# A change to a kernel

A Trainium2 kernel in Tile. Each change is traced through the code before it is run; then its result is given, and at the end why.

## The inputs

From the reference program:

~~~python
D_MODEL = 2048
BATCH = 1
SEQ = 256
DEPTH = 1
CTX_LEN = 256
GRID_W = 64
MIX_W = 2 * D_MODEL
SSD_W = MIX_W // 2
SSD_HEADS = 32
SSD_HEAD_DIM = SSD_W // SSD_HEADS
SSD_GROUPS = 8
SSD_STATE = 128
SSD_CHUNK = 128
CONV_W = 5
MLP_W = MIX_W - SSD_W
MLP_GROUPS = 16
MLP_GROUP_DIM = MLP_W // MLP_GROUPS
MLP_CHUNK = 128
GN = SSD_GROUPS * SSD_STATE
XBC_W = SSD_W + 2 * GN
DT_W = 2 * SSD_HEADS
IN_W = XBC_W + DT_W + SSD_W + 3 * MLP_W
EPS = 1e-6
kernel_name = "hybrid_ssd_chunkmlp_prefix_dit"
_drawn_inputs = setup_inputs
def setup_inputs(seed: int = 0) -> dict:
    key = jax.random.key(seed)
    ks = jax.random.split(key, 20)
    D = D_MODEL
    nrm = jax.random.normal
    x = nrm(ks[0], (BATCH, SEQ, D), jnp.float32)
    c = nrm(ks[1], (BATCH, D), jnp.float32)
    ctx = nrm(ks[2], (BATCH, CTX_LEN, D), jnp.float32)
    c_ctx = nrm(ks[3], (D,), jnp.float32)
    w_ada = nrm(ks[4], (DEPTH, D, 3 * D), jnp.float32) * (0.5 * D ** -0.5)
    b_ada = 0.01 * nrm(ks[5], (DEPTH, 3 * D), jnp.float32)
    g_pre = 1.0 + 0.05 * nrm(ks[6], (DEPTH, D), jnp.float32)
    g_post = 1.0 + 0.05 * nrm(ks[7], (DEPTH, D), jnp.float32)
    w_in = nrm(ks[8], (DEPTH, D, IN_W), jnp.float32) * D ** -0.5
    conv_w = nrm(ks[9], (DEPTH, CONV_W, XBC_W), jnp.float32) * CONV_W ** -0.5
    conv_b = 0.01 * nrm(ks[10], (DEPTH, XBC_W), jnp.float32)
    u_dt = jax.random.uniform(ks[11], (DEPTH, 2, SSD_HEADS), jnp.float32)
    dt0 = jnp.exp(u_dt * (np.log(0.1) - np.log(0.001)) + np.log(0.001))
    dt_bias = dt0 + jnp.log(-jnp.expm1(-dt0))
    a_log = jnp.log(jax.random.uniform(ks[12], (DEPTH, 2, SSD_HEADS), jnp.float32, 1.0, 16.0))
    d_skip = 1.0 + 0.1 * nrm(ks[13], (DEPTH, SSD_HEADS), jnp.float32)
    g_ssd = 1.0 + 0.05 * nrm(ks[14], (DEPTH, SSD_W), jnp.float32)
    g_v = 1.0 + 0.05 * nrm(ks[15], (DEPTH, MLP_W), jnp.float32)
    w_s = nrm(ks[16], (DEPTH, MLP_GROUPS, MLP_CHUNK, MLP_CHUNK), jnp.float32) * (0.5 * MLP_CHUNK ** -0.5)
    b_s = 1.0 + 0.05 * nrm(ks[17], (DEPTH, MLP_GROUPS, MLP_CHUNK), jnp.float32)
    g_mlp = 1.0 + 0.05 * nrm(ks[18], (DEPTH, MLP_W), jnp.float32)
    w_out = nrm(ks[19], (DEPTH, MIX_W, D), jnp.float32) * MIX_W ** -0.5
    return {"x": x, "c": c, "ctx": ctx, "c_ctx": c_ctx, "w_ada": w_ada, "b_ada": b_ada,
            "g_pre": g_pre, "g_post": g_post, "w_in": w_in, "conv_w": conv_w, "conv_b": conv_b,
            "dt_bias": dt_bias, "a_log": a_log, "d_skip": d_skip, "g_ssd": g_ssd, "g_v": g_v,
            "w_s": w_s, "b_s": b_s, "g_mlp": g_mlp, "w_out": w_out}
def setup_inputs(seed=0):
    import zlib
    import numpy as np
    out = dict(_drawn_inputs(seed))
    spreads = {}
    factors = {'ctx': 5.583,
     'c_ctx': 5.269,
     'b_ada': 4.933,
     'g_post': 3.74,
     'conv_b': 8.0,
     'd_skip': 5.914,
     'g_ssd': 5.385,
     'g_v': 8.0,
     'b_s': 6.198,
     'g_mlp': 5.461}
    for name, (base, spread) in spreads.items():
        noise = np.random.default_rng([zlib.crc32(name.encode()), seed]).standard_normal(out[name].shape)
        drawn = base * np.exp(spread * noise) if base else spread * noise
        out[name] = __import__('jax').numpy.asarray(drawn.astype(out[name].dtype))
    for name, factor in factors.items():
        out[name] = (out[name] * factor).astype(out[name].dtype)
    return out
~~~

## The kernel

This version passes the check below. Parts that the changes do not touch are left out, as marked.

~~~python
from contextlib import ExitStack
import concourse.bass as bass
import concourse.tile as tile
from concourse import mybir
from concourse.masks import make_identity
from concourse._compat import with_exitstack
F32 = mybir.dt.float32
F32R = mybir.dt.float32r
BF16 = mybir.dt.bfloat16
AF = mybir.ActivationFunctionType
ALU = mybir.AluOpType
PSUM = bass.MemoryType.PSUM
P = 128
D = 2048
KT = D // P
TOK = 512
EPS = 1e-6
NGRP = 8
FIRST = (0, 1, 2, 3, 12, 13, 15)
REST = tuple(i for i in range(32) if i not in FIRST)
NST = len(FIRST)
WST = 64 + NST * P
WH = 64 + 3 * P
NSING = 4
LAST = (-1, 4, 5, 0, 1, 2, 3, 6)
WSSD = (0, 1, 2, 3, 4, 12, 5, 6, 13, 7, 8, 14, 9, 10, 15, 11)
C_BADA, C_GPRE, C_GSSD, C_GMLP, C_BS, C_CW, C_CB, NPC = 0, 48, 64, 80, 96, 112, 272, 304
def _tile_order():
    order = []
    for g in range(NGRP):
        order += [2 * g, 2 * g + 1, 16 + g, 24 + g]
    return order
# ... lines 33 to 52 left out
):
    nc = tc.nc
    ORDER = _tile_order()
    def mkpool(**kw):
        return tc.tile_pool(reuse_waits="tile", **kw)
# ... lines 58 to 60 left out
    def load_raw(src, name):
        raw = wp["raw"].tile([P, 2048], F32, tag="raw", name=name)
        nc.sync.dma_start(raw, src)
        return raw
    def split(raw, n, name):
        hi = wp["spl"].tile([P, n], F32R, tag="hi", name=f"hi_{name}")
        lo = wp["spl"].tile([P, n], F32R, tag="lo", name=f"lo_{name}")
        nc.scalar.copy(hi, raw)
        nc.vector.tensor_tensor(lo, raw, hi.bitcast(F32), op=ALU.subtract)
        return hi, lo
    ypad = ctx.enter_context(mkpool(name="ypad", bufs=1, side="right"))
    ypad.tile([P, 120], F32, name="ypad")
    ypool = ctx.enter_context(mkpool(name="ypool", bufs=1, side="right"))
    y = ypool.tile([P, 2, D], F32, tag="big16", name="y")
# ... lines 75 to 81 left out
    pc = cpool.tile([P, NPC], F32, name="pc")
    nc.scalar.dma_start(pc, pcols)
    dtc = stp.tile([P, 64], F32, name="dtc")
    ident = cpool.tile([P, P], F32, name="ident")
    make_identity(nc, ident)
    ones = cpool.tile([P, P], F32, name="ones")
    nc.vector.memset(ones, 1.0)
    def tri(pool, name, sgn, strict):
        t = pool.tile([P, P], F32, name=name)
        nc.gpsimd.memset(t, 1.0)
        nc.gpsimd.affine_select(
            out=t, in_=t, pattern=[[sgn, P]], compare_op=ALU.is_gt if strict else ALU.is_ge,
            fill=0.0, base=0, channel_multiplier=-sgn,
        )
        return t
# ... lines 97 to 100 left out
    dsk = cpool.tile([P, 32], F32, name="dsk")
    hb = stp.tile([P, KT, 2], F32, name="hb")
    ha = stp.tile([P, KT, 2], F32, name="ha")
    bsc1 = stp.tile([P, KT], F32, name="bsc1")
    nc.vector.scalar_tensor_tensor(bsc1, pc[:, C_BADA + 16 : C_BADA + 32], 1.0, pc[:, C_GPRE : C_GPRE + 16],
                                   op0=ALU.add, op1=ALU.mult)
    gate = cpool.tile([P, 48], F32, name="gate")
    nc.gpsimd.memset(gate, 0.0)
    cpool.tile([P, 64], F32, name="cpad")
    hhi = [hpool.tile([P, TOK], F32R, name=f"hhi{k}") for k in range(KT)]
    hlo = [hpool.tile([P, TOK], F32R, name=f"hlo{k}") for k in range(KT)]
    def mm3(ps, whi, wlo, k, start, stop, lat_only=False):
        s = slice(256, 512) if lat_only else slice(0, 512)
        nc.tensor.matmul(ps, lhsT=whi, rhs=hhi[k][:, s], start=start, stop=False)
        nc.tensor.matmul(ps, lhsT=whi, rhs=hlo[k][:, s], start=False, stop=False)
        nc.tensor.matmul(ps, lhsT=wlo, rhs=hhi[k][:, s], start=False, stop=stop)
    def bc(ap, axis, n):
        u = ap.unsqueeze(axis)
        shp = list(u.shape)
        shp[axis] = n
        return u.to_broadcast(shp)
    def yseg(j):
        return y[:, j // 4, (j % 4) * 512 : (j % 4 + 1) * 512]
    zq = (yseg(2), yseg(3), yseg(7)[:, 0:256])
    zdt = yseg(1)
    slot = (1, 2, 0, 3)
# ... lines 127 to 129 left out
    at = y[:, 0, 256:512].rearrange("p (t h) -> p t h", t=4)
    fold = yseg(7)[:, 256:320]
    A = yseg(7)[:, 320:384]
# ... lines 133 to 135 left out
    def spt(shape, name):
        return sps.tile(shape, F32, tag="s", name=name)
    xT = stx.tile([P, KT, TOK], F32, name="xT")
    epsc = stp.tile([P, 1], F32, name="epsc")
    nc.vector.memset(epsc, EPS)
    sc = stp.tile([P, KT, 32], F32, name="sc")
    nc.vector.memset(sc, 0.0)
    sc2 = stp.tile([P, KT, 2], F32, name="sc2")
    nc.sync.dma_start(sc2, ccols)
    sel = stp.tile([P, 4, 32], F32, name="sel")
    nc.vector.tensor_reduce(sel[:, 0], ident.rearrange("p (g m) -> p m g", g=4), axis=mybir.AxisListType.X, op=ALU.add)
    nc.vector.tensor_copy(sel[:, 1:4], bc(sel[:, 0], 1, 3))
    ada_raw = {}
    UNITS = [(kt,) for kt in range(NSING)] + [(m, m + 1) for m in range(NSING, KT, 2)]
    def ada_place(ci):
        if ci < 2 * NSING:
            return ci // 2, 64, 8 * (ci % 2), 8
        return (ci - 2 * NSING) // 4 + NSING, 128, 4 * (ci % 4), 4
    def ada_load(*cs):
        for ci in cs:
            ada_raw[ci] = load_raw(wada[ci], f"ada_{ci}")
    ada_ps = {}
    def ada_rows(c):
        u, k0 = c // 2, 8 * (c % 2)
        if k0 == 0:
            ada_ps[u] = spt([P, 512], f"psada{u}")
        ps = ada_ps[u]
        raw = ada_raw.pop(c)
        for kk in range(8):
            g = kk % 4
            nc.tensor.matmul(ps[32 * g : 32 * g + 32, 0:256], lhsT=sc[:, k0 + kk, :], rhs=raw[:, kk * 256 : (kk + 1) * 256],
                             start=k0 == 0 and kk < 4, stop=k0 > 0 and kk >= 4)
    def ada_keep(u):
        cp = st2.tile([P, 256], F32, tag="cp", name=f"adac{u}")
        nc.vector.tensor_copy(cp, ada_ps[u][:, 0:256])
        ada_ps[u] = cp, ada_ps[u][:, 256:260]
    def ada_sum(u):
        cp, pt = ada_ps[u]
        for q in range(2):
            nc.tensor.matmul(pt[:, 2 * q : 2 * q + 2], lhsT=cp[:, q * P : (q + 1) * P], rhs=sel[:, 0, 0:2],
                             start=True, stop=True)
    def ada_one(u):
        pt = ada_ps.pop(u)[1]
        nc.scalar.activation(ha[:, u, :], pt[:, 0:2], AF.Identity, bias=bsc1[:, u : u + 1],
                             scale=pc[:, C_GPRE + u : C_GPRE + u + 1])
        nc.scalar.activation(hb[:, u, :], pt[:, 2:4], AF.Identity, bias=pc[:, C_BADA + u : C_BADA + u + 1])
    def ada_mm(ci):
        u, n, k0, nk = ada_place(ci)
        if k0 == 0:
            ada_ps[u] = spt([P, 512], f"psada{u}")
        ps = ada_ps[u]
        raw = ada_raw.pop(ci)
        for kk in range(nk):
            k = k0 + kk
            for g in range(4):
                o = (kk * 4 + g) * n
                nc.tensor.matmul(ps[32 * g : 32 * g + 32, 0:n], lhsT=sc[:, k, :], rhs=raw[:, o : o + n],
                                 start=k == 0, stop=k == KT - 1)
    def ada_fin(u):
        ps = ada_ps.pop(u)
        n = 64 * len(UNITS[u])
        ada_ps[u] = tr = st2.tile([P, 128], F32, tag="row", name=f"adat{u}")
        nc.vector.transpose(tr[:, 0:n], ps[:, 0:n])
        ada_ab(u, 0)
    def ada_ab(u, q):
        kt, tr = UNITS[u][q], ada_ps[u]
        nc.scalar.activation(ha[:, kt, :], tr[:, 64 * q : 64 * q + 2], AF.Identity, bias=bsc1[:, kt : kt + 1],
                             scale=pc[:, C_GPRE + kt : C_GPRE + kt + 1])
        nc.scalar.activation(hb[:, kt, :], tr[:, 64 * q + 32 : 64 * q + 34], AF.Identity,
                             bias=pc[:, C_BADA + kt : C_BADA + kt + 1])
    ET = mybir.EngineType
# ... lines 207 to 209 left out
    def wst_load(kt):
        w = st3.tile([P, WST], F32, tag="wst", name=f"wst{kt}")
        nc.sync.dma_start(w, wst[kt])
        wraw[kt] = w
# ... lines 214 to 216 left out
    def ada_load2(c):
        ada_raw[c] = raw = wp["raw"].tile([P, 2048], F32, tag="raw", name=f"ada_{c}")
        for hf in range(2):
            nc.sync.dma_start(raw[:, hf * 1024 : (hf + 1) * 1024], wada[c][:, hf * 1024 : (hf + 1) * 1024])
    ada_load2(1)
    wraw[0] = st3.tile([P, WST], F32, tag="wst", name="wst0")
# ... lines 223 to 231 left out
    def warm(*ns):
        for n in ns:
            nc.tensor.matmul(psw[:, 0:n], lhsT=ones, rhs=ones[:, 0:1].to_broadcast([P, n]), start=True, stop=True)
    warm(512, 512, 512, 512)
    pss = spt([P, TOK], "pss")
# ... lines 237 to 251 left out
    nc.tensor.matmul(psb, lhsT=sel.rearrange("p g m -> p (g m)"), rhs=ss4.rearrange("p (b i) -> p b i", i=32)[:, :, 0],
                     start=True, stop=True)
    rc = stp.tile([P, KT], F32, name="rc")
    nc.scalar.activation(rc, psb, AF.Sqrt, bias=epsc, scale=1.0 / D)
    nc.vector.reciprocal(rc, rc)
    nc.vector.tensor_copy(ss4.rearrange("p (b i) -> p b i", i=32), bc(rc, 2, 32))
    nc.vector.transpose(rb, ss4)
    ada_mm(0)
# ... lines 260 to 263 left out
    for i in range(6):
        psx.append(spt([P, 512], f"psx{i}") if i < 4 else acp.tile([P, 512], F32, tag="acc", name=f"psx{i}"))
# ... lines 266 to 268 left out
    def split_hi(kt, a=0, b=WST):
        if a == 0:
            sp0[kt] = (wp["spl"].tile([P, WST + 64], F32R, tag="hi", name=f"hi_st{kt}"),
                       wp["spl"].tile([P, WST - 64], F32R, tag="lo", name=f"lo_st{kt}"))
        nc.scalar.copy(sp0[kt][0][:, 64 + a : 64 + b], wraw[kt][:, a:b])
    def split_dt(kt):
        hi = sp0[kt][0]
        nc.vector.tensor_tensor(hi[:, 0:64], wraw[kt][:, 0:64], hi[:, 64:P].bitcast(F32), op=ALU.subtract)
    def split_lo(kt, a=64, b=WST):
        hi, lo = sp0[kt]
        nc.vector.tensor_tensor(lo[:, a - 64 : b - 64], wraw[kt][:, a:b], hi[:, 64 + a : 64 + b].bitcast(F32), op=ALU.subtract)
    def make_h(kt):
        sl = (slice(256, 512), slice(0, 256))
        for v, s in enumerate(sl):
            nc.vector.scalar_tensor_tensor(xT[:, kt, s], xT[:, kt, s], ha[:, kt, v : v + 1], rb[:, s],
                                           op0=ALU.mult, op1=ALU.mult)
        for v, s in enumerate(sl):
            nc.scalar.activation(hhi[kt][:, s], xT[:, kt, s], AF.Identity, bias=hb[:, kt, v : v + 1])
        for v, s in enumerate(sl):
            nc.vector.scalar_tensor_tensor(hlo[kt][:, s], xT[:, kt, s], hb[:, kt, v : v + 1],
                                           hhi[kt][:, s].bitcast(F32), op0=ALU.add, op1=ALU.subtract)
    def dt_tok():
        nc.scalar.copy(zdt, psdt)
        ps = spt([P, 4, 64], "pstok")
        for t in range(4):
            nc.tensor.matmul(ps[:, slot[t], :], lhsT=zdt[:, t * P : (t + 1) * P], rhs=fold, start=True, stop=True)
        nc.vector.tensor_tensor(zt.rearrange("p (t h) -> p t h", t=4), ps, bc(dtc, 1, 4), op=ALU.add)
    def row_steps(kt):
        m = [("m", i) for i in range(-1, NST)]
# ... lines 298 to 304 left out
        s_ = [("c", n), ("d", n), ("l", n)]
        a = [("a", c) for c in range(2 * kt + 2, min(2 * kt + 6, 2 * KT))] if n >= NSING and kt % 2 else []
        f = [("f", (n - NSING) // 2 + NSING)] if kt % 2 else []
        f2 = [("f2", (n - NSING) // 2 + NSING)] if kt % 2 else []
# ... lines 309 to 323 left out
    STEPS = {"a": ada_mm, "f": ada_fin, "f2": lambda u: ada_ab(u, 1), "r": ada_rows, "k": ada_keep, "g": ada_sum, "o": ada_one,
             "h": make_h, "c": split_hi, "d": split_dt, "l": split_lo,
             "l1": lambda n: split_lo(n, 64, WH), "l2": lambda n: split_lo(n, WH)}
    def dt_mm(kt, low):
        nc.tensor.matmul(psdt, lhsT=sp0[kt][0][:, 0:P], rhs=(hhi, hlo)[low][kt], start=kt == 0 and not low,
                         stop=kt == KT - 1 and bool(low))
    def step(kt, what, i):
        if what in STEPS:
# ... lines 332 to 336 left out
        elif i < 0:
            dt_mm(kt, 0)
            if kt == KT - 1:
                dt_mm(kt, 1)
        elif i == 0 and kt < KT - 1:
            whi, wlo = sp0[kt]
            nc.tensor.matmul(psx[0], lhsT=whi[:, P : 2 * P], rhs=hhi[kt], start=kt == 0, stop=False)
# ... lines 344 to 346 left out
        else:
            whi, wlo = sp0[kt]
            mm3(psx[i], whi[:, (i + 1) * P : (i + 2) * P], wlo[:, i * P : (i + 1) * P], kt,
                kt == 0 and i < 6, kt == KT - 1 and i != 3, ORDER[FIRST[i]] >= 24)
    split_hi(0, 0, WH)
    ada_fin(0)
# ... lines 353 to 374 left out
    drp = ctx.enter_context(mkpool(name="drp", bufs=1, space=bass.MemoryType.DRAM))
    cv1 = cvs.enter_context(mkpool(name="cv1", bufs=1))
    cv2 = cvs.enter_context(mkpool(name="cv2", bufs=2))
    cv3 = cvs.enter_context(mkpool(name="cv3", bufs=3))
    stream = [wxbc[i] for i in range(len(REST))] + [wlat[i] for i in range(64)]
    stream += [wout[16 + j] for j in range(16)] + [wout[j] for j in WSSD]
    hold = {2 * (len(stream) - 16 + n) + hf: 4 * (j - 12) + 2 * hf
            for n, j in enumerate(WSSD) if j >= 12 for hf in range(2)}
    raws, halves = {}, {}
    pos = [0, 0]
    def load_to(n):
        while pos[0] < min(n, len(stream)):
            raws[pos[0]] = load_raw(stream[pos[0]], f"w{pos[0]}")
            pos[0] += 1
    def raw_half(u):
        load_to(u // 2 + 3)
        return raws[u // 2][:, (u % 2) * 1024 : (u % 2 + 1) * 1024]
    def split_hi(u):
        raw = raw_half(u)
        hi = wp["spl"].tile([P, 1024], F32R, tag="hi", name=f"hi_w{u}")
        nc.scalar.copy(hi, raw)
        halves[u] = (hi, None)
    def split_lo(u):
        hi = halves[u][0]
        lo = wp["spl"].tile([P, 1024], F32R, tag="lo", name=f"lo_w{u}")
        nc.vector.tensor_tensor(lo, raw_half(u), hi.bitcast(F32), op=ALU.subtract)
        halves[u] = (hi, lo)
    def split_to(n):
        while pos[1] < min(n, 2 * len(stream)):
            u = pos[1]
            raw = raw_half(u)
            if u in hold:
                for q in range(2):
                    rq, t = raw[:, q * 512 : (q + 1) * 512], hold[u] + q
                    nc.scalar.copy(hhi[t], rq)
                    nc.vector.tensor_tensor(hlo[t], rq, hhi[t].bitcast(F32), op=ALU.subtract)
            else:
                halves[u] = split(raw, 1024, f"w{u}")
            pos[1] += 1
    def half(u):
        if pos[1]:
            split_to(u + 4)
        else:
            later(0.1, lambda: split_hi(u + 3))
            later(1.4, lambda: split_lo(u + 3))
        return halves.pop(u)
    queue = []
    now = [0.0]
    seq = [0]
    def later(dt, fn):
        queue.append((now[0] + dt, seq[0], fn))
        seq[0] += 1
    def pump(dt=0.0, flush=False):
        now[0] += dt
        while True:
            due = [q for q in queue if flush or q[0] <= now[0]]
            if not due:
                return
            q = min(due)
            queue.remove(q)
            q[2]()
    done = {}
    def conv_tile(i, src, d0, ds):
# ... lines 438 to 442 left out
        T = {}
        def tap0():
            if ch < 16:
                o = cv3.tile([P, n], F32, tag="xs", name=f"xbc{i}")
            else:
                o = cv2.tile([P, n], F32, tag="cs" if lat else "bs", name=f"xbc{i}")
            nc.scalar.activation(o, src, AF.Identity, bias=pc[:, C_CB + i : C_CB + i + 1], scale=cw[:, 2:3])
            T["o"] = o
        def taps():
# ... lines 452 to 454 left out
            for k in (0, 1, 3, 4):
                s = k - 2
                parts = [(o4, src4, 64)]
                if not lat:
                    parts.append((o[:, 0:256], src[:, 0:256], 256))
                for (a, z, w) in parts:
                    o0, o1 = max(0, -s), w - max(0, s)
                    ao = a[..., o0:o1]
                    zi = z[..., o0 + s : o1 + s]
                    nc.vector.scalar_tensor_tensor(ao, zi, cw[:, k : k + 1], ao, op0=ALU.mult, op1=ALU.add)
        def silu():
            nc.scalar.activation(T["o"], T["o"], AF.Silu)
            done[i] = T["o"]
        later(d0, tap0)
        later(d0 + 0.9, taps)
        later(d0 + ds, silu)
    dtt = cv1.tile([P, 4, 64], F32, name="dtt")
    ed = cv1.tile([P, 384], F32, name="ed")
    acol = yseg(7)[:, 384:512].rearrange("p (a h) -> p a h", a=4)
    arow = yseg(6)[0:32].rearrange("p (a q) -> p a q", a=4)
    acs = drp.tile([32, 4 * P], F32, name="acs")
    eu = ed.rearrange("p (u h) -> p u h", h=32)
    def wctx(t, d):
        return eu[:, 4 + t if d == 0 else t]
    def wlt(d):
        return eu[:, 3 - d]
    eac = ed[:, 192:320].rearrange("p (c d h) -> p c d h", c=2, d=2)
    eat = ed[:, 320:384].rearrange("p (d h) -> p d h", d=2)
    def dt_all():
# ... lines 484 to 499 left out
        nc.vector.scalar_tensor_tensor(dtt.rearrange("p t h -> p (t h)"), zt, 0.0, pl, op0=ALU.max, op1=ALU.add)
        nc.vector.scalar_tensor_tensor(at, dtt, -1.0, bc(A, 1, 4), op0=ALU.mult, op1=ALU.mult)
        split_lo(2)
    def dt_decay():
# ... lines 504 to 513 left out
        ]
        for n, (m, dst, src) in enumerate(terms):
            nc.tensor.matmul(pu[:, dst, :], lhsT=m, rhs=a8[:, src, :], start=n == 0, stop=n == len(terms) - 1)
        nc.scalar.activation(ed, psd, AF.Exp)
    def dt_weights():
        d8 = dtt.rearrange("p t (d h) -> p (t d) h", d=2)
        nc.vector.tensor_tensor(eu[:, 0:3], eu[:, 0:3], d8[:, 3:8:2], op=ALU.mult)
        nc.vector.tensor_tensor(eu[:, 3:6], eu[:, 3:6], d8[:, 0:5:2], op=ALU.mult)
    def dt_rows():
        psa = spt([32, 4, P], "psa")
        for d in range(2):
            for c in range(2):
                nc.tensor.matmul(psa[:, d * 2 + c, :], lhsT=at[:, 3 * c, d * 32 : (d + 1) * 32],
                                 rhs=tri_le if d == 0 else tri_ge, start=True, stop=True)
        nc.scalar.copy(arow, psa)
    def dt_out():
        nc.gpsimd.dma_start(acs, arow.rearrange("h a q -> h (a q)"))
        row_load(0)
    def dt_cols():
        pst = spt([P, 4, 32], "pst")
        for a in range(4):
            nc.tensor.transpose(pst[:, a, :], arow[:, a, :], ident[0:32, 0:32])
        nc.scalar.mul(acol, pst, -1.0)
    rows_ = {}
    def row_load(g):
        if g >= NGRP:
            return
        R = cv1.tile([P, 4, 2, 2, P], F32, tag="R", name=f"R{g}")
        nc.gpsimd.dma_start(R.rearrange("p h d c q -> p (h d c q)"),
                            acs[4 * g : 4 * g + 4, :].rearrange("h x -> (h x)").unsqueeze(0).partition_broadcast(P))
        rows_[g] = R
    gs_ = {}
    def hp(ap):
        return ap.rearrange("p (h q) -> p h q", h=4)
    def ssd_x(g, xi):
        S = gs_.setdefault(g, {})
        if xi == 0:
            S["xk"] = cv2.tile([P, 4, 256], F32, tag="xk", name=f"xk{g}")
        xk = S["xk"]
        xt = done.pop(4 * g + xi)
        p = spt([P, 4, P], f"ptx{g}{xi}")
        for t in range(4):
            nc.tensor.transpose(p[:, t, :], xt[:, t * P : (t + 1) * P], ident)
        S["ptx", xi] = p
    def ssd_xc(g, xi):
        nc.scalar.copy(gs_[g]["xk"][:, :, xi * P : (xi + 1) * P], gs_[g]["ptx", xi])
    def ssd_w(g):
        S = gs_[g]
        xk, h4 = S["xk"], slice(4 * g, 4 * g + 4)
        xw = cv1.tile([P, 2, 2, 256], F32, tag="xw", name=f"xw{g}")
        for t in range(2):
            for d in range(2):
                nc.gpsimd.tensor_tensor(hp(xw[:, t, d, :]), hp(xk[:, t, :]), bc(wctx(t, d)[:, h4], 2, 64), op=ALU.mult)
        xl = cv1.tile([P, 2, 256], F32, tag="xl", name=f"xl{g}")
        for d in range(2):
            nc.gpsimd.tensor_tensor(hp(xl[:, d, :]), hp(xk[:, 2 + d, :]), bc(wlt(d)[:, h4], 2, 64), op=ALU.mult)
        S["xw"], S["xl"] = xw, xl
    def ssd_b(g):
        bt = done[4 * g + 2]
        bk = cv1.tile([P, 4, P], F32, tag="bk", name=f"bk{g}")
        p = spt([P, 4, P], f"ptb{g}")
        for t in range(4):
            nc.tensor.transpose(p[:, t, :], bt[:, t * P : (t + 1) * P], ident)
        S = gs_.setdefault(g, {})
        S["bk"], S["ptb"] = bk, p
    def ssd_bc(g):
        nc.scalar.copy(gs_[g]["bk"], gs_[g]["ptb"])
    def ssd_d(g, c, h2):
        R = rows_[g]
        for h in (h2, h2 + 1):
            for d in range(2):
                nc.scalar.activation(R[:, h, d, c, :], R[:, h, d, c, :], AF.Identity,
                                     bias=acol[:, 2 * d + c, 4 * g + h : 4 * g + h + 1])
    def ssd_min(g, c):
        R = rows_[g]
        if c == 0:
            gs_.setdefault(g, {})["E"] = cv1.tile([P, 2, 4, P], F32, tag="E", name=f"E{g}")
        nc.vector.tensor_tensor(gs_[g]["E"][:, c], R[:, :, 0, c, :], R[:, :, 1, c, :], op=ALU.min)
        if c == 1:
            row_load(g + 1)
    def ssd_e(g):
        E = gs_[g]["E"]
        nc.scalar.activation(E, E, AF.Exp)
    def plan_d(d0, g, step):
        if g < NGRP:
            for n in range(4):
                later(d0 + n * step, lambda n=n: ssd_d(g, n // 2, 2 * (n % 2)))
    def plan_e(d0, g):
        if g < NGRP:
            later(d0, lambda: ssd_min(g, 0))
            later(d0 + 0.7, lambda: ssd_min(g, 1))
            later(d0 + 2, lambda: ssd_e(g))
    def ssd_cb(g):
        S = gs_[g]
        bt, ct = done[4 * g + 2], done[4 * g + 3]
        pcb = spt([P, 2, P], f"pcb{g}")
        for c in range(2):
            nc.tensor.matmul(pcb[:, c, :], lhsT=bt[:, 256 + c * P : 384 + c * P], rhs=ct[:, c * P : (c + 1) * P],
                             start=True, stop=True)
        S["pcb"] = pcb
    def ssd_cbm(g):
        S = gs_[g]
        cbf = cv1.tile([P, 2, P], F32, tag="cbf", name=f"cbf{g}")
        cbb = cv1.tile([P, 2, P], F32, tag="cbb", name=f"cbb{g}")
        nc.vector.tensor_tensor(cbb, S["pcb"], bc(tri_ge, 1, 2), op=ALU.mult)
        nc.vector.tensor_tensor(cbf, S["pcb"], bc(tri_le, 1, 2), op=ALU.mult)
        S["cbf"], S["cbb"] = cbf, cbb
    def ssd_states(g):
        S = gs_[g]
        bk, xw, xl = S["bk"], S["xw"], S["xl"]
        psc = spt([P, 2, 256], f"psc{g}")
        for t in range(2):
            nc.tensor.matmul(psc, lhsT=bk[:, t, :], rhs=xw[:, t], start=t == 0, stop=t == 1)
        psl = spt([P, 2, 256], f"psl{g}")
        for d in range(2):
            nc.tensor.matmul(psl[:, d, :], lhsT=bk[:, 2 + d, :], rhs=xl[:, d, :], start=True, stop=True)
        S["psc"], S["psl"] = psc, psl
    def ssd_hc(g):
        S = gs_[g]
        S["hs"] = cv1.tile([P, 2, 2, 256], F32, tag="hs", name=f"hs{g}")
        nc.scalar.copy(S["hs"].rearrange("p c d x -> p (c d) x")[:, 0:4:3, :], S["psc"])
    def ssd_hd(g):
        hs, h4 = gs_[g]["hs"], slice(4 * g, 4 * g + 4)
        for d in range(2):
            c = 1 - d
            nc.gpsimd.tensor_tensor(hp(hs[:, c, d, :]), hp(hs[:, 1 - c, d, :]), bc(eat[:, d, h4], 2, 64), op=ALU.mult)
    def ssd_hl(g):
        S = gs_[g]
        for d in range(2):
            hd = S["hs"][:, 1 - d, d, :]
            nc.vector.tensor_tensor(hd, S["psl"][:, d, :], hd, op=ALU.add)
    def ssd_mb(g, c):
        S = gs_[g]
        M = cv1.tile([P, 4, P], F32, tag="M", name=f"M{g}{c}")
        nc.gpsimd.tensor_tensor(M, bc(S["cbb"][:, c, :], 1, 4),
                                bc(dtt[:, 3 * c, 32 + 4 * g : 36 + 4 * g], 2, P), op=ALU.mult)
        S["M"] = M
    def ssd_m(g, c):
        S = gs_[g]
        E, M = S["E"], S["M"]
        for h in range(4):
            nc.vector.scalar_tensor_tensor(M[:, h, :], S["cbf"][:, c, :], dtt[:, 3 * c, 4 * g + h : 4 * g + h + 1],
                                           M[:, h, :], op0=ALU.mult, op1=ALU.add)
        nc.vector.tensor_tensor(E[:, c], M, E[:, c], op=ALU.mult)
    def yg(g, c):
        return y[:, c, g * 256 : (g + 1) * 256]
    def ssd_sk(g):
        for c in range(2):
            nc.gpsimd.tensor_tensor(hp(yg(g, c)), hp(gs_[g]["xk"][:, 2 + c, :]), bc(dsk[:, 4 * g : 4 * g + 4], 2, 64),
                                    op=ALU.mult)
    def ssd_o(g):
        S = gs_[g]
        ct, hs = done[4 * g + 3], S["hs"]
        S["pso"] = [spt([P, 2, 256], f"pso{g}{c}") for c in range(2)]
        for c in range(2):
            nc.tensor.matmul(S["pso"][c], lhsT=ct[:, c * P : (c + 1) * P], rhs=hs[:, c], start=True, stop=True)
    def ssd_yo(g, c):
        S = gs_[g]
        h4 = slice(4 * g, 4 * g + 4)
        yo = cv1.tile([P, 2, 256], F32, tag=f"yo{c}", name=f"yo{g}{c}")
        nc.vector.tensor_tensor(yo.rearrange("p d (h q) -> p d h q", h=4),
                                S["pso"][c].rearrange("p d (h q) -> p d h q", h=4),
                                bc(eac[:, c, :, h4], 3, 64), op=ALU.mult)
        S["yo", c] = yo
    def ssd_ya(g, c):
        yo = gs_[g]["yo", c]
        for d in range(2):
            nc.gpsimd.tensor_tensor(yg(g, c), yg(g, c), yo[:, d, :], op=ALU.add)
    def ssd_yd(g):
        S = gs_[g]
        E, xk = S["E"], S["xk"]
        ps = spt([P, 2, 2, P], f"psy{g}")
        for c in range(2):
            for q in range(2):
                for hh in range(2):
                    h = 2 * q + hh
                    nc.tensor.matmul(ps[64 * hh : 64 * hh + 64, c, q, :], lhsT=xk[:, 2 + c, h * 64 : (h + 1) * 64],
                                     rhs=E[:, c, h, :], start=True, stop=True)
        S["psy"] = ps
    def ssd_yc(g):
        S = gs_[g]
        S["yc"] = cv1.tile([P, 2, 2, P], F32, tag="M", name=f"yc{g}")
        nc.scalar.copy(S["yc"], S["psy"])
    def ssd_yt(g):
        S = gs_[g]
        S["pty"] = spt([P, 2, 2, P], f"pty{g}")
        for c in range(2):
            for q in range(2):
                nc.tensor.transpose(S["pty"][:, c, q, :], S["yc"][:, c, q, :], ident)
    def ssd_yf(g):
        ya = y[:, :, g * 256 : (g + 1) * 256]
        nc.vector.tensor_tensor(ya, ya, gs_[g]["pty"].rearrange("p c q k -> p c (q k)"), op=ALU.add)
    def plan_tile(i, src, d0=0.0, ds=5.2, tx=7.0, tw=1.5, late=0.0, td=0.0):
        g, r = divmod(i, 4)
        conv_tile(i, src, d0, ds)
        if r < 2:
            later(d0 + tx, lambda: ssd_x(g, r))
            later(d0 + tx + 0.7, lambda: ssd_xc(g, r))
        if r == 1:
            later(d0 + tx + tw, lambda: ssd_w(g))
            later(d0 + tx + tw + 3, lambda: ssd_sk(g))
        if r == 2:
            later(d0 + tx, lambda: ssd_b(g))
            later(d0 + tx + 0.7, lambda: ssd_bc(g))
        if r == 3:
            d0 += late
            for t, fn in [(6, ssd_cb), (6, ssd_states), (6.9, ssd_cbm), (7.6, lambda g: ssd_mb(g, 0)), (8, ssd_hc),
                          (8.7, ssd_hd), (9.4, ssd_hl), (9.5, lambda g: ssd_m(g, 0)), (11.2, lambda g: ssd_mb(g, 1)),
                          (12, ssd_o), (12.2, lambda g: ssd_m(g, 1)), (13.9, lambda g: ssd_yo(g, 0)),
                          (14.5, lambda g: ssd_yo(g, 1)), (14.7, lambda g: ssd_ya(g, 0)), (15.3, lambda g: ssd_ya(g, 1)),
                          (16 + td, ssd_yd), (16.9 + td, ssd_yc),
                          (18.6 + td, ssd_yt), (19.3 + td, ssd_yf)]:
                later(d0 + t, lambda fn=fn: fn(g))
            plan_d(d0 + 11, g + 1, 1.5)
            plan_e(d0 + 17, g + 1)
    dt_all()
    later(7.5, dt_rows)
    later(8, dt_decay)
    later(8.1, dt_out)
    later(9, dt_weights)
    later(9.2, dt_cols)
    later(2.5, lambda: nc.scalar.copy(zq[2], psx[6]))
    plan_tile(0, psx[0], 5, ds=7.5, tx=9.5)
    plan_tile(1, psx[1], 12.5, ds=8.5, tx=12.3)
    plan_tile(2, psx[2], 23.5, ds=7.5, tx=11.5)
    plan_tile(3, psx[3], 29, ds=5, late=2)
    plan_d(17, 0, 1.3)
    plan_e(22.5, 0)
    plan_tile(12, zq[0], 70, ds=7, tx=9)
    plan_tile(13, zq[1], 80, ds=7, tx=12.5)
    for n, i in enumerate(REST):
        lat = ORDER[i] >= 24
        ps = acp.tile([P, 256 if lat else 512], F32, tag="acc", name=f"psx{i}")
        for hf in range(2):
            whi, wlo = half(2 * n + hf)
            for kk in range(8):
                k = 8 * hf + kk
                w = slice(kk * P, (kk + 1) * P)
                mm3(ps, whi[:, w], wlo[:, w], k, k == 0, k == KT - 1, lat)
                if kk % 2:
                    pump(0.65 if lat else 1.3)
        if i < 8:
            plan_tile(i, ps, ds=7, tx=11.5 if i == 4 else 9, tw=12, late=10)
        else:
            plan_tile(i, ps, td=1.3 if i < 12 else 0)
        if i == 14:
            plan_tile(15, zq[2], 8, late=10)
    ssq = cpool.tile([P, 3, 2, 4], F32, name="ssq")
    rr = cpool.tile([P, 3, 2], F32, name="rr")
    def rms(i):
        nc.vector.tensor_reduce(rr[:, i, :], ssq[:, i], axis=mybir.AxisListType.X, op=ALU.add)
        nc.vector.tensor_scalar(rr[:, i, :], rr[:, i, :], 1.0 / D, EPS, op0=ALU.mult, op1=ALU.add)
        nc.scalar.activation(rr[:, i, :], rr[:, i, :], AF.Sqrt)
        nc.vector.reciprocal(rr[:, i, :], rr[:, i, :])
    lt = ExitStack()
    gs = ExitStack()
    L_ = {}
    def open_lat():
        cvs.close()
        L_["big"] = ctx.enter_context(mkpool(name="big", bufs=2, side="right"))
        L_["lt2"] = lt.enter_context(mkpool(name="lt2", bufs=2))
        gsp = gs.enter_context(mkpool(name="gsp", bufs=1))
        L_["vt"] = L_["big"].tile([P, 2, D], F32, tag="b16", name="vt")
        L_["cb2"] = gsp.tile([P, D], F32, name="cb2")
        L_["junk2"] = gsp.tile([P, D], BF16, name="junk2")
        nc.gpsimd.dma_start(L_["cb2"], crow.partition_broadcast(P))
        nc.scalar.activation(L_["cb2"], L_["cb2"], AF.Silu)
    def gate_tile(j):
        raw = load_raw(wada[2 * KT + j], f"gate{j}")
        nc.vector.scalar_tensor_tensor(L_["junk2"], raw, 1.0, L_["cb2"], op0=ALU.mult, op1=ALU.mult,
                                       accum_out=gate[:, j : j + 1])
    def gate_bcast():
        gs.close()
        gp = ctx.enter_context(mkpool(name="gp", bufs=1, side="right"))
        G = gp.tile([P, D], F32, name="G")
        L_["G"] = G
        nc.gpsimd.dma_start(G, gpost.partition_broadcast(P))
        nc.vector.tensor_tensor(gate[:, 0:16], gate[:, 0:16], pc[:, C_BADA + 32 : C_BADA + 48], op=ALU.add)
        nc.vector.tensor_copy(gate[:, 32:48], gate[:, 0:16])
        gh = gp.tile([48, P], F32R, name="gh")
        gl = gp.tile([48, P], F32R, name="gl")
        g1 = gp.tile([48, P], F32R, name="g1")
        gd = gp.tile([48, 4, P], F32R, name="gd")
        gk = gp.tile([48, KT], F32, name="gk")
        nc.scalar.copy(g1, ones[0:48])
        nc.vector.tensor_tensor(gk, ident[0:48, 0:16], ident[0:48, 32:48], op=ALU.add)
        def rows():
            ps = spt([48, P], "psgt")
            nc.tensor.matmul(ps, lhsT=gate, rhs=ident, start=True, stop=True)
            nc.scalar.copy(gh, ps)
            nc.vector.tensor_tensor(gl, ps, gh.bitcast(F32), op=ALU.subtract)
            nc.vector.tensor_copy(gh[32:48], gl[32:48].bitcast(F32))
        def expand(j):
            nc.vector.tensor_tensor(gd, bc(gh.bitcast(F32), 1, 4), bc(gk[:, 4 * j : 4 * j + 4], 2, P), op=ALU.mult)
        def spread(j):
            p = spt([P, 512], f"pg{j}")
            nc.tensor.matmul(p, lhsT=g1, rhs=gd, start=True, stop=True)
            gb = G[:, j * 512 : (j + 1) * 512]
            nc.vector.tensor_tensor(gb, p, gb, op=ALU.mult)
            if j < 3:
                expand(j + 1)
        later(2, rows)
        later(4, lambda: expand(0))
        for j in range(4):
            later(7 + 3 * j, lambda j=j: spread(j))
    def trans_split(src, j4, pair, gcol, dst_hi, dst_lo, nm):
        p = spt([P, 2, 256], f"pt{nm}{j4}{pair}")
        for jj in range(2):
            j = j4 * 4 + pair * 2 + jj
            for tk in range(2):
                nc.tensor.transpose(p[:, jj, tk * P : (tk + 1) * P], src[:, tk, j * P : (j + 1) * P], ident)
        for jj in range(2):
            j = j4 * 4 + pair * 2 + jj
            gc = pc[:, gcol + j : gcol + j + 1]
            nc.scalar.mul(dst_hi(j), p[:, jj, :], gc)
            nc.vector.scalar_tensor_tensor(dst_lo(j), p[:, jj, :], gc, dst_hi(j).bitcast(F32),
                                           op0=ALU.mult, op1=ALU.subtract)
    def lat_v(j4, pa):
        cols = slice(j4 * 512, (j4 + 1) * 512)
        for tk in range(2):
            nc.scalar.copy(L_["vt"][:, tk, cols], pa[tk])
            sqj = L_["lt2"].tile([P, 512], BF16, tag="sqj", name=f"sqv{j4}{tk}")
            nc.scalar.activation(sqj, pa[tk], AF.Square, accum_out=ssq[:, 0, tk, j4 : j4 + 1])
        if j4 == 3:
            rms(0)
    def lat_vn(j4):
        cols = slice(j4 * 512, (j4 + 1) * 512)
        gvb = L_["lt2"].tile([P, 512], F32, tag="gvb", name=f"gvb{j4}")
        nc.gpsimd.dma_start(gvb, gv[:, cols].partition_broadcast(P))
        ws = L_["lt2"].tile([P, 4, P], F32, tag="ws", name=f"ws{j4}")
        nc.gpsimd.dma_start(ws, wsp[:, 4 * j4 : 4 * j4 + 4, :])
        for tk in range(2):
            vb = L_["vt"][:, tk, cols]
            nc.vector.scalar_tensor_tensor(vb, vb, rr[:, 0, tk : tk + 1], gvb, op0=ALU.mult, op1=ALU.mult)
        L_["ws"] = ws
    def lat_sg(j4):
        ws = L_["ws"]
        L_["sg"] = []
        for tk in range(2):
            p = spt([P, 512], f"psg{j4}{tk}")
            for gi in range(4):
                g = 4 * j4 + gi
                nc.tensor.matmul(p[:, gi * P : (gi + 1) * P], lhsT=ws[:, gi, :],
                                 rhs=L_["vt"][:, tk, g * P : (g + 1) * P], start=True, stop=True)
            L_["sg"].append(p)
    def lat_u(j4, pa):
        for tk in range(2):
            ub = L_["lt2"].tile([P, 512], F32, tag="uz", name=f"ub{j4}{tk}")
            nc.scalar.copy(ub, pa[tk])
            p = L_["sg"][tk]
            for gi in range(4):
                g = 4 * j4 + gi
                s = slice(gi * P, (gi + 1) * P)
                nc.vector.scalar_tensor_tensor(L_["vt"][:, tk, g * P : (g + 1) * P], p[:, s],
                                               pc[:, C_BS + g : C_BS + g + 1], ub[:, s], op0=ALU.add, op1=ALU.mult)
    def lat_z(kind, j4, pa):
        src = L_["vt"] if kind == 2 else y
        cols = slice(j4 * 512, (j4 + 1) * 512)
        if kind == 3 and j4 == 0:
            L_["yah"] = L_["big"].tile([P, KT, 256], F32R, tag="b16", name="yah")
            L_["yal"] = L_["big"].tile([P, KT, 256], F32R, tag="b16", name="yal")
        for tk in range(2):
            sz = L_["lt2"].tile([P, 512], F32, tag="uz", name=f"sz{kind}{j4}{tk}")
# ... lines 877 to 879 left out
            sqj = L_["lt2"].tile([P, 512], BF16, tag="sqj", name=f"sq{kind}{j4}{tk}")
# ... lines 881 to 883 left out
    def lat_t(kind, j4, pair):
        if kind == 2:
            trans_split(L_["vt"], j4, pair, C_GMLP, lambda j: hhi[j][:, 0:256], lambda j: hlo[j][:, 0:256], "m")
        else:
            yah, yal = L_["yah"], L_["yal"]
            trans_split(y, j4, pair, C_GSSD, lambda j: yah[:, j, :], lambda j: yal[:, j, :], "a")
    base = 2 * len(REST)
    for blk in range(16):
        kind, j4 = divmod(blk, 4)
        if blk == 0:
            pa = [acp.tile([P, 512], F32, tag="acc", name="pa00"), spt([P, 512], "pa01")]
        elif blk % 2 == 0:
            pa = [acp.tile([P, 512], F32, tag="acc", name=f"pa{blk}{tk}") for tk in range(2)]
        else:
            pa = [spt([P, 512], f"pa{blk}{tk}") for tk in range(2)]
        if kind == 1:
            later(3 if j4 == 0 else 0, lambda j4=j4: lat_vn(j4))
            later(10, lambda j4=j4: lat_sg(j4))
        for u in range(8):
            whi, wlo = half(base + blk * 8 + u)
            for kk in range(2):
# ... lines 905 to 911 left out
                pump(1.3)
            if blk == 0 and u == 7:
                pump(flush=True)
                man.close()
                pos[1] = max(halves) + 1
                open_lat()
            if 1 <= blk < 9 and u % 4 == 1:
                gate_tile((blk - 1) * 2 + u // 4)
        if kind == 0:
            later(0, lambda j4=j4, pa=pa: lat_v(j4, pa))
        elif kind == 1:
            later(0, lambda j4=j4, pa=pa: lat_u(j4, pa))
        else:
            later(0, lambda kind=kind, j4=j4, pa=pa: lat_z(kind, j4, pa))
            for pair in range(2):
                later(5.6 + 2 * pair, lambda kind=kind, j4=j4, pair=pair: lat_t(kind, j4, pair))
        if blk == 9:
            later(3, gate_bcast)
    base += 128
    pump(flush=True)
    lt.close()
    op1 = ctx.enter_context(mkpool(name="op1", bufs=1))
    op2 = ctx.enter_context(mkpool(name="op2", bufs=2))
    G, yah, yal = L_["G"], L_["yah"], L_["yal"]
    ob = ypool.tile([P, 2, D], F32, tag="big16", name="ob")
    oss = op1.tile([P, 2, 5], F32, name="oss")
    ro = op1.tile([P, 2], F32, name="ro")
    def oproj(hf, banks, order):
        live = {}
        for (j, tk, b) in order:
# ... lines 942 to 951 left out
            nc.tensor.matmul(p, lhsT=yh[:, t], rhs=wlo[:, w], start=False, stop=False)
            nc.tensor.matmul(p, lhsT=yl[:, t], rhs=whi[:, w], start=False, stop=hf == 0 and j == 15)
    def ofinish(tk, b, c0=0, n=512, own=None):
        t = slice(tk * P, (tk + 1) * P)
        p = bk1[tk * 4 + b][:, c0 : c0 + n] if own is None else own
        for j in range(12, 16):
            wh, wl = (h[4 * (j - 12) + b][:, c0 : c0 + n] for h in (hhi, hlo))
            nc.tensor.matmul(p, lhsT=yah[:, j, t], rhs=wh, start=own is not None and j == 12, stop=False)
            nc.tensor.matmul(p, lhsT=yah[:, j, t], rhs=wl, start=False, stop=False)
            nc.tensor.matmul(p, lhsT=yal[:, j, t], rhs=wh, start=False, stop=j == 15)
    plain = [(j, tk, b) for j in range(16) for b2 in (0, 2) for tk in range(2) for b in (b2, b2 + 1)]
    bk0 = [acp.tile([P, 512], F32, tag="acc", name=f"pm{i}") if i < 2 else spt([P, 512], f"pm{i}") for i in range(8)]
# ... lines 964 to 967 left out
    bk1 = [acp.tile([P, 512], F32, tag="acc", name=f"pq{i}") if i < 2 else spt([P, 512], f"pq{i}") for i in range(8)]
    oproj(1, bk1, [o for o in plain if o[0] < 12])
    for b in range(4):
        ofinish(0, b)
    xf = [load_raw(xtok[tk], f"xf{tk}") for tk in range(2)]
    epso = op1.tile([P, 2], F32, name="epso")
    nc.vector.memset(epso, EPS)
    nc.vector.memset(oss, 0.0)
    ogs = {}
    def o_add(p, tk, c0, n):
        o = ob[:, tk, c0 : c0 + n]
        nc.vector.scalar_tensor_tensor(o, p, rr[:, 2, tk : tk + 1], o, op0=ALU.mult, op1=ALU.add)
    def o_sq(tk, i, c0, n):
        sqj = op2.tile([P, 512], BF16, tag="sqo", name=f"sqo{tk}{i}")
        nc.scalar.activation(sqj[:, 0:n], ob[:, tk, c0 : c0 + n], AF.Square, accum_out=oss[:, tk, i : i + 1])
    def o_gate(tk, c0, n):
        b, q = divmod(c0, 512)
        if q == 0:
            ogs[tk, b] = op2.tile([P, 512], F32, tag="og", bufs=5, name=f"og{tk}{b}")
        nc.vector.tensor_tensor(ogs[tk, b][:, q : q + n], ob[:, tk, c0 : c0 + n], L_["G"][:, c0 : c0 + n], op=ALU.mult)
    def o_sum(tk, b):
        o_add(bk1[tk * 4 + b], tk, 512 * b, 512)
        o_sq(tk, b, 512 * b, 512)
        o_gate(tk, 512 * b, 512)
    def o_rec(tk):
        nc.vector.reciprocal(ro[:, tk : tk + 1], ro[:, tk : tk + 1])
    def o_out(tk, b, q):
        cs = slice(b * 512, (b + 1) * 512)
        xb = xf[tk][:, cs]
        nc.vector.scalar_tensor_tensor(xb, ogs[tk, b], ro[:, tk : tk + 1], xb, op0=ALU.mult, op1=ALU.add)
        q.dma_start(out[tk * P : (tk + 1) * P, cs], xb)
# ... lines 999 to 1002 left out
    pr = acp.tile([P, 512], F32, tag="acc", name="pr")[:, 0:256]
# ... lines 1004 to 1017 left out
    px = spt([P, 512], "px")
    nc.tensor.matmul(px, lhsT=ident, rhs=xf[1][:, 1024:1536], start=True, stop=False)
    o_add(bk1[7], 1, 1536, 512)
    o_sq(1, 3, 1536, 256)
# ... lines 1022 to 1030 left out
    dg = op1.tile([P, P], F32, name="dg")
    nc.scalar.mul(dg, ident, ro[:, 1:2])
    nc.tensor.matmul(px, lhsT=dg, rhs=ogs[1, 2], start=False, stop=True)
    for b in (0, 1, 3):
        o_out(1, b, nc.sync)
    xb = xf[1][:, 1024:1536]
    nc.scalar.copy(xb, px)
    nc.scalar.dma_start(out[P : 2 * P, 1024:1536], xb)
    man.close()
_INS = ["xch", "xtok", "ccols", "crow", "wada", "pcols", "dtp", "dskip", "gpost", "gv", "wst", "wxbc", "wlat", "wsp", "wout"]
_OUTS = [((256, 2048), "float32")]
# ... lines 1042 to 1084 left out
def kernel(**inputs):
# ... lines 1086 to 1093 left out
    for name in _INS:
        a = _np.ascontiguousarray(laid[name])
        arrays[f"in_{name}_dram"] = a
        args.append(nc.dram_tensor(f"in_{name}_dram", a.shape, _mybir.dt.from_np(a.dtype), kind="ExternalInput").ap())
    for n, (shape, dtype) in enumerate(_OUTS):
        dt = _mybir.dt.from_np(_np.dtype(dtype))
        args.append(nc.dram_tensor(f"out_{n}_dram", shape, dt, kind="ExternalOutput").ap())
# ... lines 1101 to 1105 left out
~~~

## The check

Each version is built for the chip and then run in the instruction-level simulator with its race detector on. The run must end, and the outputs must be finite and agree with the reference within bounds. A version can fail by a data race, a semaphore race, a deadlock, NaN or inf, wrong values, a read of memory that it has not written, or a refusal by the build. The simulator fills memory that was never written with NaN and refuses most reads of bytes that still belong to an earlier tile. Tile gives a tile its slot at its first write; tiles of one tag take their slots in the order in which the code first writes them, while other ready work may be reordered; a deadlock over slots is found when the kernel is built.

## Change 1, to the kernel above

~~~diff
--- before.py
+++ after.py
@@ -557,27 +557,34 @@
         S["ptx", xi] = p
     def ssd_xc(g, xi):
         nc.scalar.copy(gs_[g]["xk"][:, :, xi * P : (xi + 1) * P], gs_[g]["ptx", xi])
-    def ssd_w(g):
-        S = gs_[g]
+    def ssd_w(g, n):
+        S = gs_[g]
+        if n == 0:
+            S["xw"] = [cv1.tile([P, 2, 2, 256], F32R, tag=f"xw{v}", name=f"xw{v}{g}") for v in range(2)]
+        if n == 2:
+            S["xl"] = [cv1.tile([P, 2, 256], F32R, tag=f"yo{v}", name=f"xl{v}{g}") for v in range(2)]
         xk, h4 = S["xk"], slice(4 * g, 4 * g + 4)
-        xw = cv1.tile([P, 2, 2, 256], F32, tag="xw", name=f"xw{g}")
-        for t in range(2):
-            for d in range(2):
-                nc.gpsimd.tensor_tensor(hp(xw[:, t, d, :]), hp(xk[:, t, :]), bc(wctx(t, d)[:, h4], 2, 64), op=ALU.mult)
-        xl = cv1.tile([P, 2, 256], F32, tag="xl", name=f"xl{g}")
+        S["xf"] = xf = cv1.tile([P, 2, 256], F32, tag="xf", name=f"xf{g}{n}")
         for d in range(2):
-            nc.gpsimd.tensor_tensor(hp(xl[:, d, :]), hp(xk[:, 2 + d, :]), bc(wlt(d)[:, h4], 2, 64), op=ALU.mult)
-        S["xw"], S["xl"] = xw, xl
+            nc.gpsimd.tensor_tensor(hp(xf[:, d, :]), hp(xk[:, 2 + d if n == 2 else n, :]),
+                                    bc((wlt(d) if n == 2 else wctx(n, d))[:, h4], 2, 64), op=ALU.mult)
+    def ssd_ws(g, n):
+        S = gs_[g]
+        hi, lo = S["xl"] if n == 2 else [v[:, n] for v in S["xw"]]
+        nc.scalar.copy(hi, S["xf"])
+        nc.vector.tensor_tensor(lo, S["xf"], hi.bitcast(F32), op=ALU.subtract)
     def ssd_b(g):
         bt = done[4 * g + 2]
-        bk = cv1.tile([P, 4, P], F32, tag="bk", name=f"bk{g}")
+        bk = [cv1.tile([P, 4, P], F32R, tag=f"bk{v}", name=f"bk{v}{g}") for v in range(2)]
         p = spt([P, 4, P], f"ptb{g}")
         for t in range(4):
             nc.tensor.transpose(p[:, t, :], bt[:, t * P : (t + 1) * P], ident)
         S = gs_.setdefault(g, {})
         S["bk"], S["ptb"] = bk, p
     def ssd_bc(g):
-        nc.scalar.copy(gs_[g]["bk"], gs_[g]["ptb"])
+        hi, lo = gs_[g]["bk"]
+        nc.scalar.copy(hi, gs_[g]["ptb"])
+        nc.vector.tensor_tensor(lo, gs_[g]["ptb"], hi.bitcast(F32), op=ALU.subtract)
     def ssd_d(g, c, h2):
         R = rows_[g]
         for h in (h2, h2 + 1):
@@ -622,15 +629,18 @@
         S = gs_[g]
         bk, xw, xl = S["bk"], S["xw"], S["xl"]
         psc = spt([P, 2, 256], f"psc{g}")
+        parts = ((0, 0), (0, 1), (1, 0))
         for t in range(2):
-            nc.tensor.matmul(psc, lhsT=bk[:, t, :], rhs=xw[:, t], start=t == 0, stop=t == 1)
+            for n, (a, b) in enumerate(parts):
+                nc.tensor.matmul(psc, lhsT=bk[a][:, t, :], rhs=xw[b][:, t], start=t + n == 0, stop=t == 1 and n == 2)
         psl = spt([P, 2, 256], f"psl{g}")
         for d in range(2):
-            nc.tensor.matmul(psl[:, d, :], lhsT=bk[:, 2 + d, :], rhs=xl[:, d, :], start=True, stop=True)
+            for n, (a, b) in enumerate(parts):
+                nc.tensor.matmul(psl[:, d, :], lhsT=bk[a][:, 2 + d, :], rhs=xl[b][:, d, :], start=n == 0, stop=n == 2)
         S["psc"], S["psl"] = psc, psl
     def ssd_hc(g):
         S = gs_[g]
-        S["hs"] = cv1.tile([P, 2, 2, 256], F32, tag="hs", name=f"hs{g}")
+        S["hs"] = cv1.tile([P, 2, 2, 256], F32, tag="xw1", name=f"hs{g}")
         nc.scalar.copy(S["hs"].rearrange("p c d x -> p (c d) x")[:, 0:4:3, :], S["psc"])
     def ssd_hd(g):
         hs, h4 = gs_[g]["hs"], slice(4 * g, 4 * g + 4)
@@ -710,8 +720,10 @@
             later(d0 + tx, lambda: ssd_x(g, r))
             later(d0 + tx + 0.7, lambda: ssd_xc(g, r))
         if r == 1:
-            later(d0 + tx + tw, lambda: ssd_w(g))
-            later(d0 + tx + tw + 3, lambda: ssd_sk(g))
+            for n in range(3):
+                later(d0 + tx + tw + 2.7 * n, lambda n=n: ssd_w(g, n))
+                later(d0 + tx + tw + 2.7 * n + 1.3, lambda n=n: ssd_ws(g, n))
+            later(d0 + tx + tw + 7.5, lambda: ssd_sk(g))
         if r == 2:
             later(d0 + tx, lambda: ssd_b(g))
             later(d0 + tx + 0.7, lambda: ssd_bc(g))
@@ -753,9 +765,9 @@
                 if kk % 2:
                     pump(0.65 if lat else 1.3)
         if i < 8:
-            plan_tile(i, ps, ds=7, tx=11.5 if i == 4 else 9, tw=12, late=10)
+            plan_tile(i, ps, ds=7, tx=11.5 if i == 4 else 9, tw=17 if i == 5 else 12, late=12)
         else:
-            plan_tile(i, ps, td=1.3 if i < 12 else 0)
+            plan_tile(i, ps, td=1.3 if i < 12 else 0, tw=6 if i == 17 else 1.5)
         if i == 14:
             plan_tile(15, zq[2], 8, late=10)
     ssq = cpool.tile([P, 3, 2, 4], F32, name="ssq")
~~~

### Trace

1. The hunks, in order.
- `ssd_w(g, n)`: `xw` becomes two F32R tiles (tags `xw0`, `xw1`), `xl` two F32R tiles on tags `yo0`, `yo1`, with a new staging tile `xf`. New `ssd_ws` splits `xf` on ScalarE and VectorE.
- `ssd_b`, `ssd_bc`: `bk` becomes `bk0`, `bk1`, with a new VectorE read of PSUM `ptb`.
- `ssd_states`: three matmuls per term into `psc` and `psl`.
- `ssd_hc`: `hs` moves to tag `xw1`.
- `plan_tile`: three `ssd_w`/`ssd_ws` pairs; `ssd_sk` at +7.5.
- REST loop: new `tw` and `late`.

2. Space. `cv1` has `bufs=1`. Per partition, removed: `xw` 4 KiB, `xl` 2, `bk` 2, `hs` 4 = 12. Added: `xw0` 4, `xw1` 4, `xf` 2, `bk0` 2, `bk1` 2 = 14. Growth is 2 KiB. The other pools are partly left out, so no total can be formed.

3. Operands. GpSimd writes F32 `xf` from SBUF only. The F32R writes by ScalarE and VectorE are 4-byte SBUF writes, with `hi` read back through `bitcast(F32)`. The subtract in `ssd_bc` has one PSUM input, within the limit of one. Both engines read the `ptb` bank, but the subtract reads `hi`, which the ScalarE copy writes, so it follows the copy. Shapes: `v[:, n]` is [P,2,256], as is `xf`.

4. Accumulation. `psc`: `start=t + n == 0` holds once, the stop falls on the sixth matmul, 512 columns, one bank. `psl`: d=0 runs its three matmuls, then d=1's start clears the bank's bits. The Trainium skill (PSUM — Partial Sum Buffer) says that this clears bits, not data, and that matmuls complete in program order. The d=0 sum is finished by then, so nothing is lost.

5. Clock. REST = 4..11, 14, 16..31. Each tile pumps 8 times: 10.4 for a normal tile, 5.2 for i%4==3. End times: 4:10.4, 5:20.8, 6:31.2, 7:36.4, 8:46.8, 9:57.2, 10:67.6, 11:72.8, 14:83.2, 16:93.6, 17:104.0, 18:114.4, 19:119.6, 20:130.0, 21:140.4, 22:150.8, 23:156.0. With W = d0+tx+tw, `ssd_w` runs at W, W+2.7, W+5.4, `ssd_ws` at W+1.3, W+4.0, W+6.7. `pump` picks `min(due)`, so steps queued up front run by time. The `xf` slot alternates write, read, write.

6. Slot conditions, with B the base of a group's r==3 plan. `hs` is written at B+8 and last read by `ssd_o` at B+12. The next group's `xw1` is first written at W+1.3, which must exceed B+12. `yo0` is last read at B+14.7, `yo1` at B+15.3. The next `xl` pair is written at W+6.7, which must exceed B+15.3. `ssd_states` at B+6 must follow its own W+6.7.

7. Group by group.
- g0: W=12.5+12.3+1.5=26.3, last split 33.0. B=29+2=31, states 37, `ssd_o` 43, `ssd_ya` 46.3.
- g1: W=20.8+9+17=46.8; 48.1>43, 53.5>46.3. B=36.4+12=48.4, states 54.4>53.5, `ssd_o` 60.4, `ssd_ya` 63.7.
- g2: W=57.2+7+1.5=65.7; 67.0>60.4, 72.4>63.7. B=72.8, states 78.8, `ssd_o` 84.8, `ssd_ya` 88.1.
- g3: W=80+12.5+1.5=94; 95.3 and 100.7 clear g2. B=83.2+8+10=101.2, states 107.2, `ssd_o` 113.2, `ssd_ya` 115.9 and 116.5.
- g4: W=104+7+6=117; 118.3>113.2, 123.7>116.5. B=119.6, states 125.6>123.7, `ssd_o` 131.6, `ssd_ya` 134.9.
- g5: W=140.4+8.5=148.9, last split 155.6, B=156, states 162. g6 and g7 repeat this every 36.4: next W+1.3=186.6 against `ssd_o` 168.
The `xw0`, `xw1`, `yo0`, `yo1` tags are all written in a workable order.

8. Does `hs` on `xw1` wait on itself? `ssd_hc` reads `psc`; the `xw1` readers are the `psc` matmuls at B+6, which need nothing from `hs`. The full tile gets written: slots 0 and 3 by `ssd_hc`, the other two by `ssd_hd`. `yo` at B+13.9 follows the `psl` matmuls that read `xl`. No cycle here.

9. Tags `bk0`, `bk1`. The next group's `ssd_bc` must follow this group's states. g1: 31.2+9.7=40.9>37. g2: 67.6+7.7=75.3>54.4. g3: 83.2+7.7=90.9>78.8. g4: 114.4+7.7=122.1>107.2 and before 125.6. All in order.

10. `late=12` moves all of g1's r==3 plan by 2. What does it meet?
- `xk` (two slots): g1's last read is `ssd_yd` at 48.4+16=64.4; g3's first write is 70+9.7=79.7. g2's `ssd_yd` at 90.1 precedes g4's write at 101.3. g3's at 117.2 precedes g5's at 137.7.
- `done[6]`, tag `bs` (two slots): read by `ssd_cb` at 54.4; tile 10 takes the other slot, tile 14 comes at 83.2.
- `done[7]`, tag `cs`: read until 60.4; tile 15 writes at 91.2.
- `E`: g1's last read 64.4; `plan_e(d0 + 17, 2)` writes at 65.4, then 66.1, 67.4; g2 uses it at 82.3.
- `R`: `row_load(2)` comes from `ssd_min(1, 1)` at 31+17.7=48.7; `plan_d` for g2 starts at 59.4, so `rows_[2]` exists.
- `M`/`yc`: g1's `ssd_yt` at 67.0; g2's `ssd_mb` at 80.4.

11. `ssd_sk` moves to W+7.5 and overwrites `yg(g, c)`, so it must precede `ssd_ya`. g0 33.8<45.7; g1 54.3<63.1; g2 73.2<87.5; g3 101.5<115.9; g4 124.5<134.3; g5 156.4<170.7. Do later writes hit scratch held in `y`? `zq[0]` and `zq[1]` are `y[:, 0, 1024:2048]`, read at about 70 and 80, overwritten from g4 on at 124.5. `zq[2]` is `y[:, 1, 1536:1792]`, read at 91.2, overwritten by g6. `acol` lies in g7's columns 1920:2048; its last read is `plan_d` for g7 at 192.4+11+4.5=207.9, and g7's `ssd_sk` is at 213.2+8.5+7.5=229.2. Moving later only widens these margins.

12. The weights. `wctx` and `wlt` are finished by `dt_weights` at 9, before W=26.3. `xk` is complete at d0+tx+0.7, ahead of W since tw≥1.5. For n==2, `xk[:, 2 + d]` with `wlt(d)` matches the old `xl`; for n<2, `xk[:, n]` with `wctx(n, d)` matches `xw[:, t, d]`.

13. Engine neighbours. On ScalarE, `ssd_ws` copies wait on GpSimd's `xf`; GpSimd's next `xf` write waits on the ScalarE and VectorE reads written earlier. Every wait points to an earlier step. PSUM tag `s`: no new tiles, only shifted g1 lifetimes and `ptb` held by one more reader in the same step; the pool's `bufs` line is left out. Only the lo·lo product is dropped from the values.

14. Forecast. No printed line gives a fault. The riskiest new access is g1's `ssd_states` at 54.4 reading `xl`, written at 53.5; g4's `xw1` write is closed by `tw=6 if i == 17`. Unresolved: 2 KiB more SBUF and the PSUM slot count. The version should pass.

Verdict before the run: it passes the check (chance of passing: 70 in 100).

### Result

The version passed the check.

## Why change 1 passed

A near version deadlocked:

~~~text
DeadlockException: Deadlock detected!
Tile w10_2319 (needed by I-2320, InstDMACopy from kernel.py::63) is waiting for a slot of tag 'raw' of pool 'rawp' (bufs=4); all of that tag's slots are held by w6_1797, w7_1898, w8_2017, w9_2164.
Tile yo01_2081 (needed by I-2082, InstTensorTensor from kernel.py::684) is waiting for a slot of tag 'yo1' of pool 'cv1' (bufs=1); all of that tag's slots are held by xl11_2024.
If the tiles on a line above must be live at the same time, raise bufs= for their tag or give some of them another tag.
  line 1113, in kernel: with _tile.TileContext(nc) as tc:
~~~

From that version to this one (the hunks that bear on the fault; one other is left out):

~~~diff
--- before.py
+++ after.py
@@ -558,20 +558,20 @@
     def ssd_xc(g, xi):
         nc.scalar.copy(gs_[g]["xk"][:, :, xi * P : (xi + 1) * P], gs_[g]["ptx", xi])
-    def ssd_w(g):
-        S = gs_[g]
+    def ssd_w(g, n):
+        S = gs_[g]
+        if n == 0:
+            S["xw"] = [cv1.tile([P, 2, 2, 256], F32R, tag=f"xw{v}", name=f"xw{v}{g}") for v in range(2)]
+        if n == 2:
+            S["xl"] = [cv1.tile([P, 2, 256], F32R, tag=f"yo{v}", name=f"xl{v}{g}") for v in range(2)]
         xk, h4 = S["xk"], slice(4 * g, 4 * g + 4)
-        S["xw"] = [cv1.tile([P, 2, 2, 256], F32R, tag=f"xw{v}", name=f"xw{v}{g}") for v in range(2)]
-        S["xl"] = [cv1.tile([P, 2, 256], F32R, tag=f"yo{v}", name=f"xl{v}{g}") for v in range(2)]
-        xw, xl = S["xw"][1].bitcast(F32), S["xl"][1].bitcast(F32)
-        for t in range(2):
-            for d in range(2):
-                nc.gpsimd.tensor_tensor(hp(xw[:, t, d, :]), hp(xk[:, t, :]), bc(wctx(t, d)[:, h4], 2, 64), op=ALU.mult)
+        S["xf"] = xf = cv1.tile([P, 2, 256], F32, tag="xf", name=f"xf{g}{n}")
         for d in range(2):
-            nc.gpsimd.tensor_tensor(hp(xl[:, d, :]), hp(xk[:, 2 + d, :]), bc(wlt(d)[:, h4], 2, 64), op=ALU.mult)
+            nc.gpsimd.tensor_tensor(hp(xf[:, d, :]), hp(xk[:, 2 + d if n == 2 else n, :]),
+                                    bc((wlt(d) if n == 2 else wctx(n, d))[:, h4], 2, 64), op=ALU.mult)
     def ssd_ws(g, n):
         S = gs_[g]
         hi, lo = S["xl"] if n == 2 else [v[:, n] for v in S["xw"]]
-        nc.scalar.copy(hi, lo.bitcast(F32))
-        nc.vector.tensor_tensor(lo, lo.bitcast(F32), hi.bitcast(F32), op=ALU.subtract)
+        nc.scalar.copy(hi, S["xf"])
+        nc.vector.tensor_tensor(lo, S["xf"], hi.bitcast(F32), op=ALU.subtract)
     def ssd_b(g):
         bt = done[4 * g + 2]
@@ -721,8 +721,8 @@
             later(d0 + tx + 0.7, lambda: ssd_xc(g, r))
         if r == 1:
-            later(d0 + tx + tw, lambda: ssd_w(g))
-            for n, t in enumerate((2.6, 3.9, 5.2)):
-                later(d0 + tx + tw + t, lambda n=n: ssd_ws(g, n))
-            later(d0 + tx + tw + 3, lambda: ssd_sk(g))
+            for n in range(3):
+                later(d0 + tx + tw + 2.7 * n, lambda n=n: ssd_w(g, n))
+                later(d0 + tx + tw + 2.7 * n + 1.3, lambda n=n: ssd_ws(g, n))
+            later(d0 + tx + tw + 7.5, lambda: ssd_sk(g))
         if r == 2:
             later(d0 + tx, lambda: ssd_b(g))
@@ -766,7 +766,7 @@
                     pump(0.65 if lat else 1.3)
         if i < 8:
-            plan_tile(i, ps, ds=7, tx=11.5 if i == 4 else 9, tw=12, late=10)
+            plan_tile(i, ps, ds=7, tx=11.5 if i == 4 else 9, tw=17 if i == 5 else 12, late=12)
         else:
-            plan_tile(i, ps, td=1.3 if i < 12 else 0)
+            plan_tile(i, ps, td=1.3 if i < 12 else 0, tw=6 if i == 17 else 1.5)
         if i == 14:
             plan_tile(15, zq[2], 8, late=10)
~~~

The weakest place is the reuse of the single slot of tag `yo1` by both `yo` and `xl`. The deciding rule comes from the check and the message (`bufs=1`): a tile takes the slot at its first write, in code order, and holds it until its last use.

In the near version `ssd_w` wrote `S["xl"][1]` directly, for group 1 at 20.8+9+12=41.8. Group 0's `ssd_yo(g, 1)` came later, at 31+14.5=45.5. So `xl11_2024` held the slot that `yo01_2081` needed, and its reader `ssd_states` was planned only at 36.4+10+6=52.4. The message names this pair. It does not print what stops that reader; the wait of `w10_2319` is likely backlog behind the stall. The build found the deadlock, so no program existed.

Here GpSimd writes the staging tile `xf`. The first write of `xl` is in `ssd_ws(g, 2)`, at `d0 + tx + tw + 2.7 * n + 1.3`. With `tw=17` that is 53.5, after group 0's last `ssd_ya` at 46.3. `late=12` puts `ssd_states` at 54.4, after that write. With `tw=12` the write would fall at 48.5, still in order (not run).

Group 4 likely had the same inversion in the near version, 112.5 before 115.7 (not run). Here it writes at 123.7, after 116.5. The simulator pass settles nothing about the chip.

The trace in hindsight. The forecast was right. Steps 6 and 7 decided it: step 6 required the next `xl` write to follow B+15.3, and step 7 found 53.5>46.3 for group 1, the pair on which the near version stalled. Its times recount correctly.

Step 14 is false in "g4's `xw1` write is closed by `tw=6 if i == 17`". At `tw=1.5` that write falls at 104+7+1.5+1.3=113.8, already after `ssd_o` at 113.2 (not run); `tw=6` only widens the margin.

Steps 2 and 13 stopped at left-out pool lines. The pass settles both doubts for the build: the 2 KiB fit, and PSUM tag `s` had enough slots.

To carry over. When a new tile borrows a one-slot tag from another tile, find the instruction that first writes it, not its `tile()` call. Check for every group that this write comes after the previous group's last use of the tag, or at least after that group's first write of the tag, with a last use that needs neither the new write nor work held up behind it on its engine, and that the new write comes before its own readers.
